# Transformer block with sparse, stick-breaking and memory attention and product-key experts

A Trainium2 kernel in Tile, and a series of changes to it. Each change is traced through the code, then its result is given.

`front` computes the attention parts and leaves the residual, scaled by a gain, as the pair `self.x3`, a rounded half and a remainder half, so that most products are two passes of fast matmuls in PSUM. `peer` selects product-key experts in `topk_pieces`, scatters their gates to a DRAM table with `put_gate`, and computes 128 hidden chunks with `u_chunk` into sixteen `hb` tiles of eight chunks each. Gated chunks are sorted into lists by how many tokens use a row, written to DRAM by GpSimd, and in `v_phase` 87 blocks use the matching rows of `V` and accumulate into the `out` banks. Rows that no list has room for are handled by `rest` inside a conditional block. Slots, tracked accesses and the explicit `add_manual_dep` edges on the DRAM lists order the work.

## The inputs

The reference program's inputs, by name, type and shape:

~~~text
x: float32 [1, 256, 2048]
mem: float32 [1, 256, 2048]
t5_table: float32 [32, 8]
norm_mix: float32 [1, 2048]
w_in: float32 [1, 2048, 5656]
cmp_pos_k: float32 [1, 32, 128]
cmp_w1_k: float32 [1, 4096, 128]
cmp_w2_k: float32 [1, 128, 128]
cmp_pos_v: float32 [1, 32, 128]
cmp_w1_v: float32 [1, 4096, 128]
cmp_w2_v: float32 [1, 128, 128]
w_out: float32 [1, 2048, 2048]
norm_mem_q: float32 [1, 2048]
norm_mem_kv: float32 [1, 2048]
w_mem_q: float32 [1, 2048, 512]
w_mem_k: float32 [1, 2048, 512]
w_mem_v: float32 [1, 2048, 512]
w_mem_o: float32 [1, 512, 2048]
norm_ffn: float32 [1, 2048]
peer_w_q: float32 [1, 2048, 2048]
peer_sub_keys: float32 [1, 8, 2, 128, 128]
peer_u: float32 [1, 16384, 2048]
peer_v: float32 [1, 16384, 2048]
norm_final: float32 [2048]
~~~

## The kernel

This version passes the check below. Parts that the changes do not touch are left out, as marked.

~~~python
import math
from contextlib import ExitStack
import numpy as np
import concourse.bass as bass
import concourse.tile as tile
from concourse import mybir
F32 = mybir.dt.float32
F32R = mybir.dt.float32r
U32 = mybir.dt.uint32
BF16 = mybir.dt.bfloat16
SYNC = mybir.DependencyInfo(mybir.DependencyClass.Sync, mybir.DependencyReason.DATA)
AF = mybir.ActivationFunctionType
ALU = mybir.AluOpType
AX = mybir.AxisListType
T = 256
D = 2048
KD = D // 128
DH = 128
SCALE = DH ** -0.5
EPS = 1e-6
NEG = -1e30
N_CMP = 15
HALF = 1024
RAW, HI, LO = 4, 3, 3
GROUP = 8
W = 258
PARTS = ((0, 88), (88, 128))
ONE0, ONE1, FEW0, FEW1, ALL = range(5)
CAPS = ((16, 16, 5, 5, 16), (8, 7, 3, 3, 8))
BASE, ROWS = [], []
# ... lines 31 to 33 left out
BIG = 1 << 20
class Layer:
    def __init__(self, tc, a):
        self.tc, self.nc, self.a = tc, tc.nc, a
        self.written = ([], [])
        self.spread = {}
    def raw(self, src):
        t = self.st.tile([128, 4 * W], F32, tag="raw", name="raw", bufs=RAW)[:, :HALF]
        self.nc.sync.dma_start(t, src)
        return t
    def split(self, src, eng=None):
        return self.parts(self.raw(src), eng)
    def parts(self, raw, eng=None):
        nc = self.nc
        hi = self.st.tile([128, HALF], F32R, tag="hi", name="hi", bufs=HI)
        nc.scalar.activation(hi, raw, AF.Copy)
        lo = self.st.tile([128, HALF], F32R, tag="lo", name="lo", bufs=LO)
        self.last_lo = (eng or nc.vector).tensor_tensor(out=lo, in0=raw, in1=hi.bitcast(F32), op=ALU.subtract)
        return hi, lo
    def scaled(self, raw, val):
        nc = self.nc
        hi = self.st.tile([128, HALF], F32R, tag="hi", name="hi", bufs=HI)
        nc.scalar.activation(hi, raw, AF.Copy, scale=val)
        lo = self.st.tile([128, HALF], F32R, tag="lo", name="lo", bufs=LO)
        self.last_lo = nc.vector.scalar_tensor_tensor(lo, raw, val, hi.bitcast(F32), op0=ALU.mult, op1=ALU.subtract)
        return hi, lo
    def fm_mm(self, ps, hi, lo, pair, ks, first, last, m=128):
        mm = self.nc.tensor.matmul
        for n, k in enumerate(ks):
            mm(ps, hi[:, n * m:(n + 1) * m], pair[:, k, :], start=first and n == 0, stop=False)
        for n, k in enumerate(ks):
            mm(ps[:, T:], lo[:, n * m:(n + 1) * m], pair[:, k, :T], start=False,
               stop=last and n == len(ks) - 1)
    def fm_short(self, ps, hi, lo, pair, ks, off):
        mm = self.nc.tensor.matmul
        for n, k in enumerate(ks):
            w = hi[:, off + n * 128:off + (n + 1) * 128]
            mm(ps, w, pair[:, k, :T], start=n == 0, stop=False)
            mm(ps, w, pair[:, k, T:], start=False, stop=False)
        for n, k in enumerate(ks):
            mm(ps, lo[:, off + n * 128:off + (n + 1) * 128], pair[:, k, :T], start=False,
               stop=n == len(ks) - 1)
    def fm_block(self, tiles, pair, engs=(None, None)):
        ps = self.acc([128, 2 * T])
        for hf in range(2):
            hi, lo = self.split(tiles[hf], engs[hf])
            self.fm_mm(ps, hi, lo, pair, range(hf * 8, hf * 8 + 8), hf == 0, hf == 1)
        return ps
    def join(self, ps, out):
        nc = self.nc
        nc.scalar.activation(out, ps[:, T:], AF.Copy)
        nc.vector.tensor_add(out, out, ps[:, :T])
    def acc(self, shape):
        return self.accp.tile(shape, F32, tag="acc", name="acc", bufs=3)
    def tm_block(self, tiles, pair, hook=None):
        mm = self.nc.tensor.matmul
        ps = [self.acc([128, 512]) for _ in range(2)]
        for q in range(8):
            if hook:
                hook(q)
            hi, lo = self.split(tiles[q])
            for n in range(2):
                k = 2 * q + n
# ... lines 97 to 101 left out
            for n in range(2):
                k = 2 * q + n
                for tb in range(2):
                    xh = pair[:, k, tb * 128:(tb + 1) * 128]
                    mm(ps[tb], xh, lo[:, n * 512:(n + 1) * 512], start=False, stop=k == KD - 1)
        return ps
    def make_pair(self, pair, k, src, g):
        nc = self.nc
        nc.scalar.activation(pair[:, k, :T], src, AF.Copy, scale=g)
        nc.vector.scalar_tensor_tensor(pair[:, k, T:], src, g, pair[:, k, :T].bitcast(F32),
                                       op0=ALU.mult, op1=ALU.subtract)
    def rsqrt(self, v, y, tmp):
        nc = self.nc
        nc.scalar.activation(tmp, v, AF.Sqrt)
        nc.vector.reciprocal(y, tmp)
        nc.vector.tensor_mul(tmp, y, y)
        nc.vector.tensor_mul(tmp, tmp, v)
        nc.vector.tensor_scalar(tmp, tmp, -0.5, 1.5, op0=ALU.mult, op1=ALU.add)
        nc.vector.tensor_mul(y, y, tmp)
    def rstd_rows(self, ssq, out, tag="sm", bufs=1):
        nc = self.nc
        ps = self.ps.tile([128, T], F32, tag=tag, name="ps_ssq", bufs=bufs)
        nc.tensor.matmul(ps, self.ones, ssq, start=True, stop=True)
        v, t = self.vt
        nc.vector.tensor_scalar(v, ps, 1.0 / D, EPS, op0=ALU.mult, op1=ALU.add)
        self.rsqrt(v, out, t)
    def square_sum(self, src, ssq, first, pool):
        nc = self.nc
        sq = pool.tile([128, 4, T], F32, tag="v_sb", name="sq")
# ... lines 131 to 137 left out
    def run(self):
        nc, tc, a = self.nc, self.tc, self.a
        with ExitStack() as top:
            enter = top.enter_context
            self.accs = ExitStack()
            self.accp = self.accs.enter_context(tc.tile_pool(name="accp", bufs=3, space=bass.MemoryType.PSUM))
            self.cst = enter(tc.tile_pool(name="cst", bufs=1))
            self.dram = enter(tc.tile_pool(name="dram", bufs=1, space=bass.MemoryType.DRAM))
            self.st = enter(tc.tile_pool(name="st", bufs=1))
            self.pb = enter(tc.tile_pool(name="pb", bufs=1))
            c = self.cst
            self.ident = c.tile([128, 128], F32, name="ident")
            self.iota = c.tile([128, 16], F32, name="iota")
            self.ones = c.tile([128, 128], F32, name="ones")
            self.gs = c.tile([128, 4, KD], F32, name="gs")
            self.rstd = c.tile([128, T], F32, name="rstd")
            self.rstd_c = c.tile([128, 2], F32, name="rstd_c")
# ... lines 155 to 158 left out
            self.hres = self.dram.tile([128, KD, T], F32, name="hres")
            self.rows = [self.dram.tile([n + (hi - lo) * 128, W], F32, name="rows%d" % part)
                         for part, (n, (lo, hi)) in enumerate(zip(ROWS, PARTS))]
            self.table = self.dram.tile([128 * 128 * T, 1], F32, name="table")
# ... lines 163 to 165 left out
    def front(self):
        nc, tc, a = self.nc, self.tc, self.a
        with ExitStack() as es:
            fp = es.enter_context(tc.tile_pool(name="fp", bufs=1))
            ps = es.enter_context(tc.tile_pool(name="fps", bufs=1, space=bass.MemoryType.PSUM))
            self.fp, self.ps = fp, ps
            self.vt = [fp.tile([128, T], F32, name=n) for n in ("norm_v", "norm_t")]
            self.vt2 = [fp.tile([128, 2], F32, name=n) for n in ("norm_v2", "norm_t2")]
            ssq = fp.tile([128, T], F32, tag="ssq", name="ssq_m")
            pair = fp.tile([128, KD, 2 * T], F32R, tag="pair", name="pair_m")
            memT = fp.tile([128, KD, T], F32, tag="big", name="memT")
            vm = fp.tile([128, 2, 512], F32, name="vm")
            kmT = fp.tile([128, 4, T], F32, name="kmT")
            def mem_pair(q):
                if q > 1 and q % 2 == 0:
                    self.square_sum(memT[:, 2 * q - 4:2 * q, :], ssq, q == 2, fp)
                if q % 2 == 0:
                    cs = slice(2 * q, 2 * q + 4)
                    nc.sync.dma_start(memT[:, cs, :], a["memT"][:, cs, :])
                for k in range(2 * q, 2 * q + 2):
                    self.make_pair(pair, k, memT[:, k, :], self.gs[:, 1, k:k + 1])
            p = self.tm_block([a["w_mem_v"][q] for q in range(8)], pair, mem_pair)
            self.square_sum(memT[:, 12:, :], ssq, False, fp)
            rstd_m = fp.tile([128, T], F32, tag="rstd_m", name="rstd_m")
            self.rstd_rows(ssq, rstd_m)
            rstd_mt = fp.tile([128, 2], F32, name="rstd_mt")
# ... lines 192 to 194 left out
            xp = self.pb.tile([128, KD, 2 * T], F32R, tag="pairb", name="pair_x")
            ssq = fp.tile([128, T], F32, tag="ssq", name="ssq_x")
            xT = fp.tile([128, KD, T], F32, tag="big", name="xT")
# ... lines 198 to 212 left out
            rstd_t = fp.tile([128, 2], F32, name="rstd_t")
            self.rstd_columns(ssq, rstd_t)
            self.qscale = fp.tile([128, 2], F32, name="qscale")
# ... lines 216 to 219 left out
            for n, name in enumerate(("k_cmp", "v_cmp", "k_slc", "k_win")):
                kv[name] = fp.tile([128, 2, T], F32, name=name)
# ... lines 222 to 227 left out
            qT = fp.tile([128, 8, T], F32, tag="qT", name="qT")
# ... lines 229 to 232 left out
            vt = fp.tile([128, 2, 512], F32, name="vt")
# ... lines 234 to 238 left out
            op = fp.tile([128, 16, 2 * T], F32R, tag="pair", name="pair_o")
# ... lines 240 to 242 left out
            v_sb = fp.tile([128, 2, 1024], F32, tag="v_sb", name="v_sb")
            zero = fp.tile([128, 8 * T], F32, tag="qT", name="zero")
# ... lines 245 to 250 left out
            def clear(after):
                if todo:
                    dst, n = todo.pop(0)
                    ins = nc.gpsimd.dma_start(dst, zero[:, :n])
                    tc.add_manual_dep(ins.ins, after.ins.name, SYNC, reason="not before there is room")
# ... lines 256 to 260 left out
            sbm = fp.tile([128, 384], F32, name="sbm")
            nc.gpsimd.dma_start(sbm, a["sbmask"])
            tri = fp.tile([128, 128], F32, tag="tri", name="tri")
            nc.gpsimd.dma_start(tri, a["tri"])
            for h in range(8):
                qk = []
                for n in range(2):
                    p = self.fm_block(a["w_sb"][h, n], xp)
                    t = fp.tile([128, T], F32, tag="qk%d" % n, name="qk", bufs=2)
# ... lines 270 to 275 left out
            hT = fp.tile([128, KD, T], F32, tag="big", name="hT")
            for q in range(4):
                nc.gpsimd.dma_start(hT[:, q * 4:(q + 1) * 4, :], a["xT"][:, q * 4:(q + 1) * 4, :])
            ssq = fp.tile([128, T], F32, tag="ssq", name="ssq_h")
            hp = self.pb.tile([128, KD, 2 * T], F32R, tag="pairb", name="pair_h")
            for b in range(KD):
                p = self.fm_block(a["w_out"][b], op)
                t = fp.tile([128, T], F32, tag="half", name="half", bufs=2)
# ... lines 284 to 292 left out
            scale = fp.tile([128, 2], F32, name="scale_q")
            self.rstd_columns(ssq, scale)
            nc.vector.tensor_scalar_mul(scale, scale, SCALE)
            neg = fp.tile([128, 2], F32, name="scale_n")
            nc.vector.tensor_scalar_mul(neg, scale, -1.0)
            om = fp.tile([128, 4, 2 * T], F32R, tag="om", name="pair_om")
            qms = []
            for h in range(4):
                p = self.fm_block(a["w_mem_q"][h], hp)
                qm = fp.tile([128, T], F32, tag="qk0", name="qm", bufs=2)
# ... lines 303 to 305 left out
            self.x3 = self.pb.tile([128, KD, 2 * T], F32R, tag="pairb", name="pair_f")
# ... lines 307 to 318 left out
    def rstd_columns(self, ssq, out, tag="sm", bufs=1):
        nc = self.nc
        p = self.ps.tile([128, 2], F32, tag=tag, name="ps_col", bufs=bufs)
        for tb in range(2):
            nc.tensor.matmul(p[:, tb:tb + 1], ssq[:, tb * 128:(tb + 1) * 128], self.ones[:, :1],
                             start=True, stop=True)
        v, t = self.vt2
        nc.vector.tensor_scalar(v, p, 1.0 / D, EPS, op0=ALU.mult, op1=ALU.add)
        self.rsqrt(v, out, t)
    def bias_table(self):
        nc, a, fp = self.nc, self.a, self.fp
        tab = fp.tile([32, 8], F32, name="tab")
        nc.gpsimd.dma_start(tab, a["t5_table"])
        hot = fp.tile([32, 512], F32, tag="l", name="hot", bufs=2)
        nc.gpsimd.dma_start(hot, a["bucket"])
        neg = fp.tile([8, 512], F32, tag="l", name="neg", bufs=2)
        nc.gpsimd.dma_start(neg, a["future"])
        p = self.ps.tile([8, 512], F32, tag="sm", name="ps_bias", bufs=1)
        nc.tensor.matmul(p, tab, hot, start=True, stop=True)
        row = fp.tile([8, 512], F32, tag="p", name="row", bufs=2)
        nc.vector.tensor_add(row, p, neg)
        dr = self.dram.tile([8, 512], F32, name="bias_rows")
        nc.gpsimd.dma_start(dr, row)
        rev = fp.tile([128, 2, 8, T], F32, tag="pair", name="rev")
# ... lines 343 to 345 left out
        turn = fp.tile([128, 128], F32, tag="tri", name="turn")
        nc.gpsimd.dma_start(turn, a["turn"])
        self.late = fp.tile([128, 1], F32, name="late")
        nc.gpsimd.dma_start(self.late, a["late"])
        self.bias = fp.tile([128, 2, 8, T], F32, tag="big", name="bias")
        def turned():
            for tb in range(2):
                for h in range(0, 8, 2):
                    p = self.ps.tile([128, 2, T], F32, tag="lg", name="ps_turn", bufs=2)
                    nc.tensor.matmul(p, turn, rev[:, tb, h:h + 2, :], start=True, stop=True)
                    nc.scalar.activation(self.bias[:, tb, h:h + 2, :], p, AF.Copy)
        return turned
    def compress_consts(self, which):
        nc, a, fp = self.nc, self.a, self.fp
        pos = fp.tile([128, 32], F32, name="pos_" + which)
        nc.gpsimd.dma_start(pos, a["cmp_pos_" + which])
        w2 = fp.tile([128, 128], F32, name="w2_" + which)
        nc.gpsimd.dma_start(w2, a["cmp_w2_" + which])
        return pos, w2
    def compress(self, kT, which, consts):
        nc, a, fp = self.nc, self.a, self.fp
        pos, w2 = consts
        blk = fp.tile([128, 32, 2, N_CMP], F32, tag="p", name="blk", bufs=2)
# ... lines 369 to 374 left out
        ph = self.ps.tile([2 * N_CMP, 128], F32, tag="sm", name="ps_hid", bufs=1)
# ... lines 376 to 381 left out
        hd = fp.tile([2 * N_CMP, 128], F32, tag="hd", name="hd")
        nc.scalar.activation(hd, ph, AF.Gelu_apprx_tanh)
        ph = self.ps.tile([128, 2 * N_CMP], F32, tag="sm", name="ps_hidT", bufs=1)
        nc.tensor.transpose(ph, hd, self.ident[:2 * N_CMP, :2 * N_CMP])
        hid = fp.tile([128, 2 * N_CMP], F32, tag="hid", name="hid")
        nc.vector.tensor_copy(hid, ph)
        if which == "k":
            out = fp.tile([128, 2 * N_CMP], F32, name="kc")
            p = self.ps.tile([128, 2 * N_CMP], F32, tag="sm", name="ps_kc", bufs=1)
            nc.tensor.matmul(p, w2, hid, start=True, stop=True)
            nc.vector.tensor_copy(out, p)
        else:
            out = fp.tile([N_CMP, 2, 128], F32, name="vc")
            p = self.ps.tile([N_CMP, 2, 128], F32, tag="sm", name="ps_vc", bufs=1)
# ... lines 396 to 399 left out
    def gates(self, xp):
        nc, a, fp = self.nc, self.a, self.fp
        src = fp.tile([128, KD * 24], F32, tag="l", name="wg", bufs=2)
        nc.sync.dma_start(src, a["w_gate"])
        hi = self.st.tile([128, HALF], F32R, tag="hi", name="wgh", bufs=HI)[:, :KD * 24]
        nc.scalar.activation(hi, src, AF.Copy)
        lo = self.st.tile([128, HALF], F32R, tag="lo", name="wgl", bufs=LO)[:, :KD * 24]
# ... lines 407 to 409 left out
        gT = fp.tile([24, T], F32, name="gT")
# ... lines 411 to 413 left out
        p = self.ps.tile([128, 2, 24], F32, tag="sm", name="ps_gt", bufs=1)
        for tb in range(2):
            nc.tensor.transpose(p[:, tb, :], gT[:, tb * 128:(tb + 1) * 128], self.ident[:24, :24])
        out = fp.tile([128, 2, 24], F32, name="gates")
        nc.vector.tensor_copy(out, p)
        return out
    def softmax_rows(self, l, n, s, gate, e):
        nc, fp = self.nc, self.fp
        m = fp.tile([128, 4], F32, tag="m", name="m", bufs=3)
        nc.vector.tensor_reduce(out=m[:, :n], in_=l, axis=AX.X, op=ALU.max, negate=True)
        z = fp.tile([128, 4], F32, tag="z", name="z", bufs=3)
# ... lines 425 to 433 left out
    def nsa(self, g, tb, qT, kv, vt, gates, op):
# ... lines 435 to 438 left out
        po = ps.tile([128, 512], F32, tag="po", name="ps_po", bufs=1)
        started = False
        for n, name in enumerate(("k_slc", "k_win")):
            l = fp.tile([128, 4, T], F32, tag="l", name="l", bufs=2)
            for r2 in range(2):
                pl = ps.tile([128, 2, T], F32, tag="lg", name="ps_l", bufs=2)
# ... lines 445 to 450 left out
            e = fp.tile([128, 4, T], F32, tag="p", name="e", bufs=2)
            self.softmax_rows(l[:, :, :s], 4, s, gt[:, g * 4:g * 4 + 4, n + 1], e)
            for sb in range(tb + 1):
                pt = ps.tile([128, 512], F32, tag="tp", name="ps_t", bufs=1)
# ... lines 455 to 457 left out
                eT = fp.tile([128, 512], F32, tag="pT", name="eT", bufs=2)
# ... lines 459 to 462 left out
        pl = ps.tile([128, 4, 16], F32, tag="sm", name="ps_lc", bufs=1)
# ... lines 464 to 466 left out
        l = fp.tile([128, 4, 16], F32, tag="lc", name="lc")
        nc.vector.scalar_tensor_tensor(l[:, :, :N_CMP], pl[:, :, :N_CMP], self.qscale[:, tb:tb + 1],
                                       self.bias[:, tb, g * 4:g * 4 + 4, 31::16], op0=ALU.mult, op1=ALU.add)
        e = fp.tile([128, 4, 16], F32, tag="ec", name="ec")
        gc = gt[:, g * 4:g * 4 + 4, 0]
        if tb == 0:
            gv = fp.tile([128, 4], F32, tag="gv", name="gv")
# ... lines 474 to 476 left out
        pt = ps.tile([16, 512], F32, tag="tp", name="ps_tc", bufs=1)
        for r in range(4):
            nc.tensor.transpose(pt[:N_CMP, r * 128:(r + 1) * 128], e[:, r, :N_CMP], self.ident)
        eT = fp.tile([16, 512], F32, tag="eTc", name="eTc")
# ... lines 481 to 484 left out
    def out_pair(self, op, hs, tq, src):
        nc = self.nc
        hi = op[:, hs, tq]
        nc.scalar.activation(hi, src, AF.Copy)
        return nc.vector.tensor_tensor(out=op[:, hs, T + tq.start:T + tq.stop], in0=src, in1=hi.bitcast(F32),
                                       op=ALU.subtract)
    def stick(self, h, q, k, v_sb, sbm, tri, op):
        nc, fp, ps = self.nc, self.fp, self.ps
        pz = ps.tile([128, 512], F32, tag="lg", name="ps_z", bufs=2)
        nc.tensor.matmul(pz[:, :256], k[:, :128], q, start=True, stop=True)
        nc.tensor.matmul(pz[:, 256:384], k[:, 128:], q[:, 128:], start=True, stop=True)
        w = lambda tag: fp.tile([128, 384], F32, tag=tag, name=tag, bufs=2)
# ... lines 497 to 504 left out
        pc = ps.tile([128, 512], F32, tag="lg", name="ps_c", bufs=2)
# ... lines 506 to 509 left out
        po = ps.tile([128, 512], F32, tag="po", name="ps_so", bufs=1)
# ... lines 511 to 514 left out
    def mem_head(self, h, qm, scale, neg, kmT, vm, om):
        nc, fp, ps = self.nc, self.fp, self.ps
        pl = ps.tile([128, 2, T], F32, tag="lg", name="ps_ml", bufs=2)
        for tb in range(2):
            nc.tensor.matmul(pl[:, tb, :], qm[:, tb * 128:(tb + 1) * 128], kmT[:, h, :], start=True, stop=True)
        m = fp.tile([128, 2], F32, tag="mm", name="mm", bufs=2)
        nc.vector.tensor_reduce(out=m, in_=pl, axis=AX.X, op=ALU.max)
        nc.vector.tensor_mul(m, m, neg)
        e = fp.tile([128, 2, T], F32, tag="l", name="em", bufs=2)
        z = fp.tile([128, 2], F32, tag="mz", name="mz", bufs=2)
# ... lines 525 to 530 left out
        pt = ps.tile([128, 512], F32, tag="tp", name="ps_mt", bufs=1)
# ... lines 532 to 535 left out
        eT = fp.tile([128, 512], F32, tag="pT", name="eTm", bufs=2)
        nc.scalar.activation(eT, pt, AF.Copy)
        po = ps.tile([128, 512], F32, tag="po", name="ps_mo", bufs=1)
# ... lines 539 to 542 left out
    def peer(self):
        nc, tc, a = self.nc, self.tc, self.a
        with ExitStack() as es:
            self.ba = ba = es.enter_context(tc.tile_pool(name="ba", bufs=1, reuse_waits="tile"))
            self.gw = es.enter_context(tc.tile_pool(name="gw", bufs=1, reuse_waits="tile"))
# ... lines 548 to 550 left out
            self.total = [ba.tile([128, 128], F32, name="total%d" % tb) for tb in range(2)]
            self.place = [ba.tile([128, 128], U32, name="place%d" % tb) for tb in range(2)]
            token = ba.tile([128, 2], F32, name="token")
            nc.gpsimd.dma_start(token, a["token"])
            self.token = token
            self.listing = False
            puts = self.puts = []
            def some(n):
                for _ in range(n):
                    if puts:
                        puts.pop(0)()
            with ExitStack() as e2:
                ps = self.ps = e2.enter_context(tc.tile_pool(name="ups", bufs=2, reuse_waits="tile", space=bass.MemoryType.PSUM))
                pieces = []
                with tc.tile_pool(name="tk", bufs=1, reuse_waits="tile") as tk:
                    self.tk = tk
                    self.gate = [tk.tile([128, 128], F32, name="gate%d" % tb) for tb in range(2)]
                    self.spot = [tk.tile([128, 128], F32, name="spot%d" % tb) for tb in range(2)]
                    self.vt = [tk.tile([128, T], F32, name=n) for n in ("norm_v", "norm_t")]
                    self.vt2 = [tk.tile([128, 2], F32, name=n) for n in ("norm_v2", "norm_t2")]
                    self.rstd_columns(self.rstd, self.rstd_c, "sc", 2)
                    self.rstd_rows(self.rstd, self.rstd, "sc", 2)
                    i16 = self.i16 = self.iota[:, :16]
                    for h in range(8):
                        sk = tk.tile([128, 2, 128], F32, tag="sk", name="sk", bufs=2)
                        nc.sync.dma_start(sk, a["subkeys"][:, 2 * h:2 * h + 2, :])
                        pq = []
                        for p2 in range(2):
                            p = self.fm_block(a["w_pq"][2 * h + p2], self.x3)
                            q = tk.tile([128, T], F32, tag="q", name="q", bufs=4)
                            self.join(p, q)
                            pq.append(q)
                            if pieces:
                                pieces.pop(0)()
                            some(4)
                        for tb in range(2):
                            pieces += self.topk_pieces(h, tb, pq, sk)
                    c = 0
                    while pieces:
                        self.u_chunk(c, False)
                        c += 1
                        pieces.pop(0)()
                        some(4)
                    assert c <= 8 * GROUP, c
                self.bb = bb = es.enter_context(tc.tile_pool(name="bb", bufs=1, reuse_waits="tile"))
                for b in range(8):
                    self.hidden_tile(bb)
                cl = self.cl = es.enter_context(tc.tile_pool(name="cl", bufs=1, reuse_waits="tile"))
                self.before = cl.tile([128, 128], F32, name="before")
                nc.gpsimd.dma_start(self.before, a["before"])
                self.count = cl.tile([128, 2, 128], F32, name="count")
                self.over = cl.tile([128, 2], F32, name="over")
                self.plan()
                end = c + (len(puts) + 3) // 4
                first = (end + 18 + GROUP - 1) // GROUP * GROUP
                early = list(range(0, first, 4))
                done = {}
                part = 0
                late = []
                while c < 128:
                    if c % GROUP == 3 and c + 5 >= first and c + 5 < 128:
                        self.table_read(self.buf[(c + 5) // GROUP][:, :, :T], c + 5)
                    if c >= end + 14 and early:
                        g = early.pop(0)
                        t = self.st.tile([128, 4 * W], F32, tag="raw", name="gates", bufs=RAW)
                        t = t[:, :4 * T].rearrange("p (i t) -> p i t", t=T)
                        self.table_read(t, g)
                        done.setdefault(c + 1, []).append((g, t))
                    self.u_chunk(c, c >= first)
                    for g, t in done.pop(c, []):
                        d = self.buf[g // GROUP][:, g % GROUP:g % GROUP + 4, :T]
                        nc.vector.tensor_mul(d, d, t)
                        self.counts(g, g + 4)
                    some(4)
                    if c >= first and (c % 4 == 3 or c >= 124):
                        self.counts(c if c >= 124 else c - 3, c + 1)
                    c += 1
                    if part == 0 and c >= PARTS[0][1] and not early and not done:
                        late = self.lists(0, ps, "sc", 2)
                        part = 1
                    if part == 1 and not late and not self.sets:
                        for k in range(11):
                            self.fetch(k)
                    for _ in range(4):
                        if late:
                            late.pop(0)()
                assert part == 1 and self.sets and not late and not puts
            self.accs.close()
            self.v_phase()
    def hidden_tile(self, pool):
        t = pool.tile([128, GROUP, W], F32, tag="hb", name="hb", bufs=8)
        g = len(self.buf)
        self.nc.sync.dma_start(t[:, :, T:].bitcast(U32), self.a["number"][:, g * GROUP:(g + 1) * GROUP, :])
        self.buf.append(t)
    def table_read(self, dst, i):
        n = dst.shape[1]
        ins = self.nc.gpsimd.dma_start(dst, self.by_key[:, i * T:(i + n) * T].rearrange("j (i t) -> j i t", t=T))
        for old in self.spread.values():
            for w in old:
                self.tc.add_manual_dep(ins.ins, w.ins.name, SYNC, reason="gates of the table")
    def u_chunk(self, i, gated, engs=(None, None)):
        nc, a = self.nc, self.a
        p = self.fm_block(a["U"][i], self.x3, engs)
        dst = self.buf[i // GROUP][:, i % GROUP, :T]
        t = self.gw.tile([128, T], F32, tag="a", name="ut", bufs=2) if gated else dst
        self.join(p, t)
        nc.vector.tensor_mul(t, t, self.rstd)
        nc.scalar.activation(t, t, AF.Gelu_apprx_tanh)
        if gated:
            nc.vector.tensor_mul(dst, dst, t)
    def counts(self, lo, hi):
        b, lo0 = lo // GROUP, lo // GROUP * GROUP
        for i in range(lo, hi, 2):
            n = min(2, hi - i)
            t = self.gw.tile([128, 2, T], BF16, tag="b", name="signs", bufs=2)[:, :n, :]
            self.nc.scalar.activation(t, self.buf[b][:, i - lo0:i - lo0 + n, :T], AF.Sign)
            self.nc.vector.tensor_reduce(out=self.count[:, :, i:i + n],
                                         in_=t.rearrange("p i (b t) -> p b i t", b=2),
                                         axis=AX.X, op=ALU.add, apply_absolute_value=True)
    def ranks(self, flags, n, k, pool, tag, bufs):
        nc, cl = self.nc, self.cl
        p = pool.tile([128, 4, 128], F32, tag=tag, name="ps_tot", bufs=bufs)
        for j in range(k):
            nc.tensor.matmul(p[:n, j, :], flags[:, j, :], self.ones, start=True, stop=True)
        tot = self.st.tile([128, 4 * W], F32, tag="raw", name="tot", bufs=RAW)
        tot = tot[:, :512].rearrange("p (k e) -> p k e", k=4)
        nc.vector.tensor_copy(tot[:n, :k], p[:n, :k])
        p = pool.tile([128, 4, 128], F32, tag=tag, name="ps_rank", bufs=bufs)
        for j in range(k):
            nc.tensor.matmul(p[:, j, :n], self.before, flags[:, j, :], start=True, stop=False)
            nc.tensor.matmul(p[:, j, :n], tot[:n, j, :], self.before[:n, :n], start=False, stop=True)
        return p
    def lists(self, part, pool, tag, bufs):
        nc, tc, cl = self.nc, self.tc, self.cl
        lo, hi = PARTS[part]
        n = hi - lo
        v = nc.vector
        cap, base = CAPS[part], BASE[part]
        t = lambda tag, k: cl.tile([128, k, n], F32, tag=tag, name=tag)
        c = self.count[:, :, lo:hi]
        both = t("both", 1)
        v.tensor_mul(both[:, 0], c[:, 0], c[:, 1])
        f, ok = t("f", 4), t("ok", 4)
        for j in range(2):
            v.scalar_tensor_tensor(ok[:, j], both[:, 0], 0.0, c[:, j], op0=ALU.is_equal, op1=ALU.mult)
        v.tensor_scalar(f[:, 0:2], ok[:, 0:2], 1.0, None, op0=ALU.is_equal)
        v.tensor_scalar(f[:, 2:4], ok[:, 0:2], 2.0, None, op0=ALU.is_ge)
        v.tensor_scalar(both[:, 0], both[:, 0], 0.0, None, op0=ALU.is_gt)
        p = self.ranks(f, n, 4, pool, tag, bufs)
        for j in range(4):
            v.scalar_tensor_tensor(ok[:, j], p[:, j, :n], float(cap[j] * 128), f[:, j], op0=ALU.is_lt, op1=ALU.mult)
        v.tensor_sub(f, f, ok)
        for j in range(4):
            v.scalar_tensor_tensor(ok[:, j], p[:, j, :n], float(base[j] - BIG), ok[:, j], op0=ALU.add, op1=ALU.mult)
        for j in range(4):
            v.tensor_add(both[:, 0], both[:, 0], f[:, j])
        p = self.ranks(both, n, 1, pool, tag, bufs)
        limit = float(cap[ALL] * 128)
        x = f[:, 0]
        v.tensor_scalar(x, p[:, 0, :n], limit, ROWS[part] - limit - base[ALL], op0=ALU.is_ge, op1=ALU.mult)
        v.scalar_tensor_tensor(x, p[:, 0, :n], float(base[ALL] - BIG), x, op0=ALU.add, op1=ALU.add)
        v.tensor_mul(x, x, both[:, 0])
        for j in range(4):
            v.tensor_add(x, x, ok[:, j])
        v.tensor_scalar(x, x, float(BIG), None, op0=ALU.add)
        where = cl.tile([128, n], U32, tag="where", name="where")
        v.tensor_copy(where, x)
        v.tensor_reduce(out=self.over[:, part:part + 1], in_=both[:, 0], axis=AX.X, op=ALU.add)
        def write(i):
            ins = nc.gpsimd.indirect_dma_start(
                out=self.rows[part], out_offset=bass.IndirectOffsetOnAxis(ap=where[:, i - lo:i - lo + 1], axis=0),
                in_=self.buf[i // GROUP][:, i % GROUP, :], in_offset=None,
                bounds_check=ROWS[part] + n * 128 - 1, oob_is_err=False)
            tc.declare_no_dep(ins.ins, group="rows%d" % part, reason="rows of their own")
            tc.add_to_no_dep_group("rows%d" % part, ins.ins)
            self.written[part].append(ins)
            return ins
        return [(lambda i=i: write(i)) for i in range(lo, hi)]
    def topk_pieces(self, h, tb, pq, sk):
        nc, tk = self.nc, self.tk
        st = {}
        w = lambda shape, tag, dt=F32, bufs=2: tk.tile(shape, dt, tag=tag, name=tag, bufs=bufs)
        def best16(src, n, val, idx):
            nc.vector.max(out=val[:, 0:8], in_=src)
            nc.vector.max_index(out=idx[:, 0:8], in_max=val[:, 0:8], in_values=src)
            rest = w([128, 256], "rest")
            nc.vector.match_replace(out=rest[:, :n], in_to_replace=val[:, 0:8], in_values=src, imm_value=-3.0e38)
            nc.vector.max(out=val[:, 8:16], in_=rest[:, :n])
            nc.vector.max_index(out=idx[:, 8:16], in_max=val[:, 8:16], in_values=rest[:, :n])
        def keys():
            p = self.ps.tile([128, 2, 128], F32, tag="sc", name="ps_s")
# ... lines 742 to 744 left out
            nc.scalar.activation(st["s"], p, AF.Copy, scale=self.rstd_c[:, tb:tb + 1])
# ... lines 746 to 749 left out
        def pairs():
            v = st["v"]
            cand = w([128, 16, 16], "cand")
            nc.vector.tensor_tensor(out=cand, in0=v[:, 0, :].unsqueeze(2).to_broadcast([128, 16, 16]),
                                    in1=v[:, 1, :].unsqueeze(1).to_broadcast([128, 16, 16]), op=ALU.add)
            st["bs"] = w([128, 16], "bs")
            st["bi"] = w([128, 16], "bi", U32)
            best16(cand.rearrange("p a b -> p (a b)"), 256, st["bs"], st["bi"])
        def gate():
# ... lines 759 to 768 left out
            ab = w([128, 2, 16], "ab", U32)
            nc.vector.tensor_scalar(ab[:, 0, :], st["bi"], 4, None, op0=ALU.logical_shift_right)
            nc.vector.tensor_scalar(ab[:, 1, :], st["bi"], 15, None, op0=ALU.bitwise_and)
            st["abf"] = w([128, 2, 16], "abf")
# ... lines 773 to 787 left out
        def sums():
# ... lines 789 to 802 left out
            self.puts.extend((lambda s=s: self.put_gate(h, tb, s)) for s in range(h * 16, (h + 1) * 16))
        def first():
            keys()
        def second():
            pairs()
            gate()
        def third():
            ids()
            sums()
        return [first, second, third]
    def put_gate(self, h, tb, s):
# ... lines 814 to 819 left out
        for w in self.spread.get((h - 1, tb), []):
            tc.add_manual_dep(ins.ins, w.ins.name, SYNC, reason="the same place")
        self.spread.setdefault((h, tb), []).append(ins)
    def plan(self):
        self.seq, self.ends, self.sets, self.index = [], [], {}, {}
        self.homes = ([self.ba] * 8 + [self.bb] * 3 + [self.ba] * 8 + [self.bb] * 5) * 4
        a, b = CAPS
        for lists in (((0, ONE0, 0, 6), (0, FEW0, 0, a[FEW0])),
                      ((0, ONE0, 6, a[ONE0]), (0, ONE1, 0, a[ONE1]), (0, FEW1, 0, a[FEW1]), (0, ALL, 0, a[ALL])),
                      ((1, ONE0, 0, b[ONE0]), (1, ONE1, 0, b[ONE1] - 3), (1, FEW0, 0, b[FEW0]), (1, ALL, 0, b[ALL])),
                      ((1, ONE1, b[ONE1] - 3, b[ONE1]), (1, FEW1, 0, b[FEW1]))):
            todo = []
            for part, cls, lo, hi in lists:
                todo += [((k + 0.5 - lo) / (hi - lo), part, cls, k) for k in range(lo, hi)]
            self.seq += [x[1:] for x in sorted(todo)]
            self.ends.append(len(self.seq))
    def after(self, ins, part):
        assert len(self.written[part]) == PARTS[part][1] - PARTS[part][0]
        for w in self.written[part]:
            self.tc.add_manual_dep(ins.ins, w.ins.name, SYNC, reason="rows of the lists")
    def listed(self, part, cls):
        n, r = CAPS[part][cls], BASE[part][cls]
        return self.rows[part][r:r + n * 128, :].rearrange("(k p) w -> p k w", p=128)
    def fetch(self, i):
        nc = self.nc
        part, cls, k = self.seq[i]
        if (part, cls) not in self.index:
            t = self.cl.tile([128, CAPS[part][cls]], U32, name="index%d%d" % (part, cls))
            ins = nc.gpsimd.dma_start(t.unsqueeze(2), self.listed(part, cls)[:, :, T:T + 1].bitcast(U32))
            self.after(ins, part)
            self.index[part, cls] = t
        raw = self.homes[i].tile([128, GROUP * W], F32, tag="hb", name="vrows", bufs=8)[:, :D]
        nc.gpsimd.indirect_dma_start(
            out=raw, out_offset=None, in_=self.a["V"],
            in_offset=bass.IndirectOffsetOnAxis(ap=self.index[part, cls][:, k:k + 1], axis=0),
            bounds_check=16383, oob_is_err=False)
        self.sets[i] = raw
    def v_phase(self):
        nc, tc, a = self.nc, self.tc, self.a
        fin = self.pb.tile([128, 4, D], F32, tag="pairb", name="fin")
# ... lines 860 to 863 left out
        with ExitStack() as es:
            psum = lambda n: tc.tile_pool(name=n, bufs=1, reuse_waits="tile", space=bass.MemoryType.PSUM)
# ... lines 866 to 868 left out
            def bank(tb):
                ps = es.enter_context(psum("vps%d" % tb))
                out.append([ps.tile([128, 512], F32, name="out%d%d" % (tb, q)) for q in range(4)])
            def products(tb, hf, h, vh, vl, last=False):
                hh, hl = h
                first = not started[tb]
                for q in range(2):
                    mm(out[tb][hf * 2 + q], hh, vh[:, q * 512:(q + 1) * 512], start=first, stop=False)
                for q in range(2):
                    mm(out[tb][hf * 2 + q], hl, vh[:, q * 512:(q + 1) * 512], start=False, stop=False)
                for q in range(2):
                    ins = mm(out[tb][hf * 2 + q], hh, vl[:, q * 512:(q + 1) * 512], start=False, stop=last)
                if hf == 1:
                    started[tb] = True
                return ins
            def hidden_pair(src):
                n = src.shape[-1]
                hh = vw.tile([128, T], F32R, tag="a", name="hh", bufs=2)[:, :n]
                nc.scalar.activation(hh, src, AF.Copy)
                hl = vw.tile([128, T], F32R, tag="b", name="hl", bufs=2)[:, :n]
                nc.vector.tensor_tensor(out=hl, in0=src, in1=hh.bitcast(F32), op=ALU.subtract)
                return hh, hl
            rows = []
            def load(i):
                if not rows:
                    t = self.st.tile([128, 4 * W], F32, tag="raw", name="listed", bufs=RAW)
                    end = min(e for e in self.ends if e > i)
                    rows[:] = [t[:, k * W:(k + 1) * W] for k in range(min(4, end - i))]
                    for k in range(len(rows)):
                        part, cls, n = self.seq[i + k]
                        ins = nc.sync.dma_start(rows[k], self.listed(part, cls)[:, n, :])
                        self.after(ins, part)
                return rows.pop(0)
            def block(i):
                part, cls, k = self.seq[i]
                if i + 11 < len(self.seq):
                    self.fetch(i + 11)
                raw = self.sets.pop(i)
                listed = load(i)
                tbs = (0, 1) if cls == ALL else (cls % 2,)
                for tb in tbs:
                    left[tb] -= 1
                if cls < FEW0:
                    src = listed[:, cls * 128:(cls + 1) * 128]
                    val = vw.tile([128, 1], F32, tag="ft", name="val", bufs=2)
                    nc.vector.tensor_reduce(out=val, in_=src, axis=AX.X, op=ALU.add)
                    hot = vw.tile([128, T], F32R, tag="a", name="hot", bufs=2)[:, :128]
                    nc.vector.tensor_scalar(hot, src, 0.0, None, op0=ALU.not_equal)
                    for hf in range(2):
                        vh, vl = self.scaled(raw[:, hf * HALF:(hf + 1) * HALF], val)
                        tb = tbs[0]
                        first, last = not started[tb], left[tb] == 0
                        for q in range(2):
                            mm(out[tb][hf * 2 + q], hot, vh[:, q * 512:(q + 1) * 512], start=first, stop=False)
                        for q in range(2):
                            mm(out[tb][hf * 2 + q], hot, vl[:, q * 512:(q + 1) * 512], start=False, stop=last)
                    started[tb] = True
                    return
                h = hidden_pair(listed[:, :T] if cls == ALL else listed[:, tbs[0] * 128:(tbs[0] + 1) * 128])
                for hf in range(2):
                    vh, vl = self.parts(raw[:, hf * HALF:(hf + 1) * HALF])
                    for tb in tbs:
                        tq = slice(tb * 128, (tb + 1) * 128) if cls == ALL else slice(0, 128)
                        products(tb, hf, [x[:, tq] for x in h], vh, vl, left[tb] == 0)
            at = [0]
            def run(upto, beside=[], after=0):
                first = at[0]
                while at[0] < self.ends[upto]:
                    block(at[0])
                    if at[0] - first >= after and beside:
                        ins = beside.pop(0)()
                        tc.add_manual_dep(ins.ins, self.last_lo.ins.name, SYNC, reason="one per block")
                    at[0] += 1
            bank(0)
            with psum("cps") as cps:
                late = self.lists(1, cps, "sc", 2)
                tot = cps.tile([128, 2], F32, name="ps_over")
# ... lines 946 to 949 left out
                flag = self.cl.tile([128, 1], F32, name="flag")
                nc.vector.tensor_add(flag, self.over[:, 0:1], self.over[:, 1:2])
                self.flag = self.cl.tile([128, 1], mybir.dt.int32, name="flag_i")
# ... lines 953 to 964 left out
            one = vw.tile([128, 1], F32, tag="fy", name="one", bufs=2)
# ... lines 966 to 968 left out
            sq = self.st.tile([128, HALF], F32, tag="hi", name="sq", bufs=HI)[:, :512]
            def squares(tb):
                z = vw.tile([128, 4], F32, tag="fz", name="fz", bufs=2)
                for q in range(4):
                    nc.scalar.activation(sq, out[tb][q], AF.Square, accum_out=z[:, q:q + 1])
                return z
            def root(z):
                v = vw.tile([128, 1], F32, tag="fv", name="fv", bufs=2)
                nc.vector.tensor_reduce(out=v, in_=z, axis=AX.X, op=ALU.add)
                nc.vector.tensor_scalar(v, v, 1.0 / D, EPS, op0=ALU.mult, op1=ALU.add)
                y = vw.tile([128, 1], F32, tag="fy", name="fy", bufs=2)
                t = vw.tile([128, 1], F32, tag="ft", name="ft", bufs=2)
                self.rsqrt(v, y, t)
                return y
            def store(tb, q):
                cs = slice(q * 512, (q + 1) * 512)
                nc.sync.dma_start(a["out"][tb * 128:(tb + 1) * 128, cs], fin[:, 3 - 3 * tb, cs])
# ... lines 986 to 1009 left out
    def rest(self, hidden_pair, products):
# ... lines 1011 to 1013 left out
        with tc.If(count > 0):
            order = self.st.tile([128, HALF], F32R, tag="lo", name="order", bufs=LO).bitcast(F32)[:, :128]
            nc.sync.dma_start(order, a["order"])
            for part, (lo, hi) in enumerate(PARTS):
                n = hi - lo
                x = cl.tile([128, n], F32, tag="x", name="rest_x")
# ... lines 1020 to 1022 left out
                at = cl.tile([128, n], U32, tag="where", name="rest_at")
                nc.vector.tensor_copy(at, x)
                for j in range(n):
                    t = self.st.tile([128, 4 * W], F32, tag="raw", name="rest_h", bufs=RAW)
# ... lines 1027 to 1032 left out
                    idf = self.gw.tile([128, 1], F32, tag="idf", name="idf", bufs=2)
                    nc.vector.tensor_copy(idf, t[:, T:T + 1].bitcast(U32))
                    for hf in range(2):
                        e2 = self.gw.tile([128, 1], F32, tag="e2", name="e2", bufs=2)
                        nc.vector.tensor_scalar(e2, idf, 2.0, float(hf), op0=ALU.mult, op1=ALU.add)
                        e2i = self.gw.tile([128, 1], U32, tag="e2i", name="e2i", bufs=2)
                        nc.vector.tensor_copy(e2i, e2)
                        raw = self.st.tile([128, 4 * W], F32, tag="raw", name="rest_v", bufs=RAW)[:, :HALF]
# ... lines 1041 to 1047 left out
def _fm(w):
    k, c = w.shape
    return np.ascontiguousarray(
        w.reshape(k // 1024, 8, 128, c // 128, 128).transpose(3, 0, 2, 1, 4).reshape(c // 128, k // 1024, 128, 1024))
def _tm(w):
    k, c = w.shape
    return np.ascontiguousarray(w.reshape(k // 256, 2, 128, c).transpose(0, 2, 1, 3).reshape(k // 256, 128, 2 * c))
def _cols(v):
    return v.reshape(-1, 128).T
def _bucket(n):
    n = np.maximum(n, 0)
    nf = np.maximum(n, 1).astype(np.float32)
    large = 16 + (np.log(nf / np.float32(16)) / np.float32(math.log(8.0)) * np.float32(16)).astype(np.int32)
    return np.where(n < 16, n, np.minimum(large, 31))
def arrays_of(x, mem, t5_table, norm_mix, w_in, cmp_pos_k, cmp_w1_k, cmp_w2_k, cmp_pos_v, cmp_w1_v,
# ... lines 1063 to 1096 left out
    r["iota"] = np.tile(np.arange(128, dtype=f), (128, 1))
    dist = 255 - np.arange(512)
    r["bucket"] = ((np.arange(32)[:, None] == _bucket(dist)[None]) & (dist >= 0)).astype(f)
    r["future"] = np.tile(np.where(dist >= 0, 0.0, NEG).astype(f), (8, 1))
# ... lines 1101 to 1111 left out
def kernel(**inputs):
# ... lines 1113 to 1116 left out
    aps = {n: nc.dram_tensor(n, v.shape, mybir.dt.from_np(v.dtype), kind="ExternalInput").ap()
           for n, v in arrays.items()}
    aps["out"] = nc.dram_tensor("out", (T, D), F32, kind="ExternalOutput").ap()
# ... lines 1120 to 1124 left out
~~~

## The check

Each version is built for the chip and then run in the instruction-level simulator with its race detector on. The run must end, and the outputs must be finite and agree with the reference within bounds. A version can fail by a data race (a PSUM bank conflict among them), a semaphore race, a deadlock, NaN or inf, wrong values, a read of memory that it has not written, or a refusal by the build. The simulator fills memory that was never written with NaN and refuses most reads of bytes that still belong to an earlier tile. Tile gives a tile its slot at its first write; tiles of one tag take their slots in the order in which the code first writes them, while other ready work may be reordered; a deadlock over slots is found when the kernel is built.

## Change 1, to the kernel above

~~~diff
--- before.py
+++ after.py
@@ -628,9 +628,8 @@
                     if part == 0 and c >= PARTS[0][1] and not early and not done:
                         late = self.lists(0, ps, "sc", 2)
                         part = 1
-                    if part == 1 and not late and not self.sets:
-                        for k in range(11):
-                            self.fetch(k)
+                    if part == 1 and not late and len(self.sets) < 11:
+                        self.fetch(len(self.sets))
                     for _ in range(4):
                         if late:
                             late.pop(0)()
~~~

The change replaces the single burst of eleven `self.fetch(k)` calls with one `self.fetch(len(self.sets))` per pass of the chunk loop until `self.sets` holds eleven entries. Two things are to be checked: whether at least eleven passes remain before `c` reaches 128 once `late` is empty, and whether each fetch takes an `hb` slot whose hidden tile has had its last access.

Each head adds six pieces; 14 of 48 are popped in the head loop, so `c` is 34 after `while pieces`. From the third pop on, `some(4)` takes four of 256 puts per pop, 184 in all, leaving 72. So `end` is 52, `first` is 72, and 18 early groups are read in passes 66 to 83. `lists(0, ...)` is called at `c` = 88. Its 88 writes go four per pass, at `c` = 88 to 109, the last four after the fetch test. Fetches therefore come at `c` = 110 to 120, eleven of the nineteen passes that remain. `len(self.sets)` names 0 to 10, and `block(0)` continues with 11.

Part 0 is chunks 0 to 87, `self.buf[0]` to `self.buf[10]`: eight tiles made before `bb` opens and three in `bb`. `self.homes` sends fetches 0 to 7 to `ba` and 8 to 10 to `bb`. When `late` is empty, every `write(i)` is traced, which `after` asserts. Later passes touch `self.buf[11]` and up, so each of these slots becomes free without waiting for a fetch.

Verdict: it passes the check.

Result: the version passed the check.

## Change 2, on top of change 1

~~~diff
--- before.py
+++ after.py
@@ -26,6 +26,8 @@
 W = 258
 PARTS = ((0, 88), (88, 128))
 ONE0, ONE1, FEW0, FEW1, ALL = range(5)
+WHOLE_HEADS = (2, 4, 6)
+WHOLE_CHUNKS = (0, 1, 3, 5, 7)
 CAPS = ((16, 16, 5, 5, 16), (8, 7, 3, 3, 8))
 BASE, ROWS = [], []
 for caps in CAPS:
@@ -78,6 +80,13 @@
         for hf in range(2):
             hi, lo = self.split(tiles[hf], engs[hf])
             self.fm_mm(ps, hi, lo, pair, range(hf * 8, hf * 8 + 8), hf == 0, hf == 1)
+        return ps
+    def whole_block(self, tiles, x):
+        ps = self.acc([128, T])
+        for k in range(KD):
+            if k % 8 == 0:
+                w = self.raw(tiles[k // 8])
+            self.nc.tensor.matmul(ps, w[:, k % 8 * 128:(k % 8 + 1) * 128], x[:, k, :], start=k == 0, stop=k == KD - 1)
         return ps
     def join(self, ps, out):
         nc = self.nc
@@ -571,23 +580,39 @@
                     self.rstd_columns(self.rstd, self.rstd_c, "sc", 2)
                     self.rstd_rows(self.rstd, self.rstd, "sc", 2)
                     i16 = self.i16 = self.iota[:, :16]
+                    whole = tk.tile([128, KD, T], F32, name="whole")
+                    for q in range(4):
+                        xs = slice(q * 4, q * 4 + 4)
+                        x32 = self.x3[:, xs, :].bitcast(F32)
+                        nc.gpsimd.tensor_add(whole[:, xs, :], x32[:, :, :T], x32[:, :, T:])
+                        nc.gpsimd.tensor_tensor(out=whole[:, xs, :], in0=whole[:, xs, :],
+                                                in1=self.rstd.unsqueeze(1).to_broadcast([128, 4, T]), op=ALU.mult)
                     for h in range(8):
                         sk = tk.tile([128, 2, 128], F32, tag="sk", name="sk", bufs=2)
                         nc.sync.dma_start(sk, a["subkeys"][:, 2 * h:2 * h + 2, :])
                         pq = []
                         for p2 in range(2):
-                            p = self.fm_block(a["w_pq"][2 * h + p2], self.x3)
                             q = tk.tile([128, T], F32, tag="q", name="q", bufs=4)
-                            self.join(p, q)
+                            if h in WHOLE_HEADS:
+                                p = self.whole_block(a["w_pq"][2 * h + p2], whole)
+                                nc.scalar.activation(q, p, AF.Copy)
+                            else:
+                                p = self.fm_block(a["w_pq"][2 * h + p2], self.x3)
+                                self.join(p, q)
                             pq.append(q)
                             if pieces:
                                 pieces.pop(0)()
                             some(4)
                         for tb in range(2):
                             pieces += self.topk_pieces(h, tb, pq, sk)
+                    for q in range(4):
+                        xs = slice(q * 4, q * 4 + 4)
+                        nc.scalar.activation(self.x3[:, xs, :T], whole[:, xs, :], AF.Copy)
+                        nc.vector.tensor_tensor(out=self.x3[:, xs, T:], in0=whole[:, xs, :],
+                                                in1=self.x3[:, xs, :T].bitcast(F32), op=ALU.subtract)
                     c = 0
                     while pieces:
-                        self.u_chunk(c, False)
+                        self.u_chunk(c, False, whole if c in WHOLE_CHUNKS else None)
                         c += 1
                         pieces.pop(0)()
                         some(4)
@@ -602,7 +627,7 @@
                 self.over = cl.tile([128, 2], F32, name="over")
                 self.plan()
                 end = c + (len(puts) + 3) // 4
-                first = (end + 18 + GROUP - 1) // GROUP * GROUP
+                first = (end + 24 + GROUP - 1) // GROUP * GROUP
                 early = list(range(0, first, 4))
                 done = {}
                 part = 0
@@ -610,7 +635,7 @@
                 while c < 128:
                     if c % GROUP == 3 and c + 5 >= first and c + 5 < 128:
                         self.table_read(self.buf[(c + 5) // GROUP][:, :, :T], c + 5)
-                    if c >= end + 14 and early:
+                    if c >= end + 18 and early:
                         g = early.pop(0)
                         t = self.st.tile([128, 4 * W], F32, tag="raw", name="gates", bufs=RAW)
                         t = t[:, :4 * T].rearrange("p (i t) -> p i t", t=T)
@@ -633,7 +658,7 @@
                     for _ in range(4):
                         if late:
                             late.pop(0)()
-                assert part == 1 and self.sets and not late and not puts
+                assert part == 1 and len(self.sets) == 11 and not late and not puts
             self.accs.close()
             self.v_phase()
     def hidden_tile(self, pool):
@@ -647,13 +672,16 @@
         for old in self.spread.values():
             for w in old:
                 self.tc.add_manual_dep(ins.ins, w.ins.name, SYNC, reason="gates of the table")
-    def u_chunk(self, i, gated, engs=(None, None)):
+    def u_chunk(self, i, gated, whole=None):
         nc, a = self.nc, self.a
-        p = self.fm_block(a["U"][i], self.x3, engs)
         dst = self.buf[i // GROUP][:, i % GROUP, :T]
+        if whole is not None:
+            p = self.whole_block(a["U"][i], whole)
+            nc.scalar.activation(dst, p, AF.Gelu_apprx_tanh)
+            return
+        p = self.fm_block(a["U"][i], self.x3)
         t = self.gw.tile([128, T], F32, tag="a", name="ut", bufs=2) if gated else dst
         self.join(p, t)
-        nc.vector.tensor_mul(t, t, self.rstd)
         nc.scalar.activation(t, t, AF.Gelu_apprx_tanh)
         if gated:
             nc.vector.tensor_mul(dst, dst, t)
@@ -741,7 +769,7 @@
             for n in range(2):
                 nc.tensor.matmul(p[:, n, :], pq[n][:, tb * 128:(tb + 1) * 128], sk[:, n, :], start=True, stop=True)
             st["s"] = w([128, 2, 128], "s")
-            nc.scalar.activation(st["s"], p, AF.Copy, scale=self.rstd_c[:, tb:tb + 1])
+            nc.scalar.activation(st["s"], p, AF.Copy, scale=1.0 if h in WHOLE_HEADS else self.rstd_c[:, tb:tb + 1])
             st["v"] = w([128, 2, 16], "v")
             st["i"] = w([128, 2, 16], "i", U32)
             for n in range(2):
~~~

The change computes some heads and chunks with single fp32 matmuls on a normalised copy `whole`, rewrites `self.x3` from it, and delays the early gate reads. Two things are to be checked: whether every product from `self.x3` or `whole` receives `rstd` exactly once, and whether the later `first` and `end + 18` still leave passes for the list writes and eleven fetches before `c` reaches 128.

`whole` is the sum of both halves of `self.x3` times `self.rstd`. Heads 2, 4 and 6 multiply it by `w_pq`, and `keys` scales them by 1.0. The other five heads use `self.x3` before it is rewritten, and `keys` scales them by `self.rstd_c`. After the head loop both halves of `self.x3` are rewritten from `whole`; that write is tracked behind the heads' matmuls. `u_chunk` then reads normalised data from either operand, and its `tensor_mul` by `self.rstd` is gone. Each product gets the factor once.

The loop starts at `c` = 34 with 72 puts left (48 pieces less 14; 256 puts less 46 times four), so `end` is 52 and `first` is (52 + 24 + 7) // 8 * 8 = 80. The 20 early groups are read in passes 70 to 89, the last one multiplied in pass 90. `lists(0, ...)` comes at `c` = 91, its 88 writes at 91 to 112, and the eleven fetches at 113 to 123, before 128. `len(self.sets) == 11` holds.

Verdict: it passes the check.

Result: the version passed the check.

## Change 3, to the kernel above

~~~diff
--- before.py
+++ after.py
@@ -898,7 +898,7 @@
                         part, cls, n = self.seq[i + k]
                         ins = nc.sync.dma_start(rows[k], self.listed(part, cls)[:, n, :])
                         self.after(ins, part)
-                return rows.pop(0)
+                return rows[i % 4]
             def block(i):
                 part, cls, k = self.seq[i]
                 if i + 11 < len(self.seq):
~~~

The change makes `load` return `rows[i % 4]` and leave the list `rows` intact, where it used to remove and return the first entry. Two things are to be checked: whether `if not rows` still causes a new `listed` tile to be loaded once the current group's blocks are done, and whether `i % 4` is the position of block `i` in its group, given the cuts at `self.ends`.

`self.ends` is 11, 58, 81, 87, so block 0 fills `rows` with `min(4, end - i)` = 4 entries. Nothing removes an entry once `load` ends in `return rows[i % 4]`, so `if not rows` is true once, and all 87 blocks read one `listed` tile.

A group cut at 11 would make block 11's position 0, while 11 % 4 is 3. With one group kept, blocks from 4 on take rows of blocks 0 to 3. That second fault gives wrong values, but only in a run; the build stops before.

It stops at `with tc.If(count > 0):`. The block is scheduled as one unit, and its loop takes `rest_h` and `rest_v` from tag "raw", using all `RAW` = 4 slots. `rest` adds to `out` through `products`, and `block` closes a bank at `left[tb] == 0`, so blocks follow the `If`. Their `lo` tiles come behind `order`. The `If` waits for the fourth slot, `listed` holds it for those blocks, and they wait for the `If`.

Verdict: it deadlocks.

Result: the version deadlocked.

~~~text
DeadlockException: Deadlock detected!
Tile vrows_24120 (needed by I-24123, InstDMACopy from kernel.py::852) is waiting for a slot of tag 'hb' of pool 'ba' (bufs=8); all of that tag's slots are held by vrows_16109, vrows_16151, vrows_16177, vrows_16217, vrows_16241, vrows_16269, vrows_16293, vrows_16333.
Tile val_24152 (needed by I-24153, InstTensorReduce from kernel.py::914) is waiting for a slot of tag 'ft' of pool 'gw' (bufs=2); all of that tag's slots are held by val_24036, val_24100.
Tile vrows_24418 (needed by I-24421, InstDMACopy from kernel.py::852) is waiting for a slot of tag 'hb' of pool 'bb' (bufs=8); all of that tag's slots are held by vrows_16083, vrows_16357, vrows_16381, vrows_24032, vrows_24056, vrows_24096, vrows_24364, vrows_24392.
[cut]
~~~

## Change 4, to the kernel above

~~~diff
--- before.py
+++ after.py
@@ -890,11 +890,10 @@
                 return hh, hl
             rows = []
             def load(i):
-                if not rows:
+                if i % 4 == 0:
                     t = self.st.tile([128, 4 * W], F32, tag="raw", name="listed", bufs=RAW)
-                    end = min(e for e in self.ends if e > i)
-                    rows[:] = [t[:, k * W:(k + 1) * W] for k in range(min(4, end - i))]
-                    for k in range(len(rows)):
+                    rows[:] = [t[:, k * W:(k + 1) * W] for k in range(4)]
+                    for k in range(min(4, len(self.seq) - i)):
                         part, cls, n = self.seq[i + k]
                         ins = nc.sync.dma_start(rows[k], self.listed(part, cls)[:, n, :])
                         self.after(ins, part)
~~~

The change makes `load` fetch listed rows in groups of four aligned to `i % 4 == 0`, no longer cutting a group at the entries of `self.ends`. Two things are to be checked: whether all writes of a part are in `self.written[part]` when a group reaching past an end calls `self.after`, and whether `rows.pop(0)` returns the row of `self.seq[i]` for every `i`, including the last group.

Part 0 fills `self.seq[0]` to `self.seq[57]`, so block 47's `self.fetch(58)` makes the first part 1 index and its `after` asserts all 40 writes. The group 56 to 59 is loaded later, at block 56, so every write it names is listed.

Four pops empty `rows` at each multiple of 4. The last group starts at 84 and loads `min(4, 87 - 84)` = 3 rows for blocks 84 to 86, so each block gets its own row.

`run` can stop at the ends 11, 58 and 81, none a multiple of 4, so groups 8–11, 56–59 and 80–83 cross them. `rest` adds to `out` through `products`, and `block` closes a bank at `left[tb] == 0`, so its `If` stands at such an end with blocks behind it. The `If` starts as one unit and needs all `RAW` = 4 slots for `rest_h` and `rest_v`; the crossing `listed` tile leaves three. Its remaining rows are read into `hot` or `hh`, tag "a", behind the `hidden_pair` tiles of the `If`. The `If` waits for `listed`, and `listed` for the `If`.

Verdict: it deadlocks.

Result: the version deadlocked.

~~~text
DeadlockException: Deadlock detected!
Tile vrows_24195 (needed by I-24198, InstDMACopy from kernel.py::852) is waiting for a slot of tag 'hb' of pool 'ba' (bufs=8); all of that tag's slots are held by vrows_16164, vrows_16211, vrows_16237, vrows_16277, vrows_16301, vrows_16334, vrows_16358, vrows_16398.
Tile vrows_24503 (needed by I-24506, InstDMACopy from kernel.py::852) is waiting for a slot of tag 'hb' of pool 'bb' (bufs=8); all of that tag's slots are held by vrows_16138, vrows_16422, vrows_16451, vrows_24102, vrows_24126, vrows_24166, vrows_24449, vrows_24477.
Tile rest_h_16513 (needed by I-16505, BassTileConditionalBlock from kernel.py::1013) is waiting for a slot of tag 'raw' of pool 'st' (bufs=4); only 1 of that tag's slots is held (by listed_16426), but this control-flow block can't start until as many are free as its body uses.
[cut]
~~~
